# Moving the first product of each side modulation accumulation from the Vector engine to the Scalar engine in the fast feed-forward layers

A Trainium2 kernel in raw Bass, reviewed for correctness before it was run.

## The reference

~~~python
import math
import jax, jax.numpy as jnp
from jax import lax
import numpy as np
D_MODEL = 1024
BATCH = 1
SEQ = 512
DEPTH = 2
CTX_LEN = 256
GRID_W = 64
N_MOD = 9
ATTN_WIDTH = 512
CONV_WIDTH = 256
FOURIER_WIDTH = 256
MIX_WIDTH = ATTN_WIDTH + CONV_WIDTH + FOURIER_WIDTH
N_HEADS = 4
HEAD_DIM = 64
V_DIM = 2 * HEAD_DIM
QK_WIDTH = N_HEADS * 2 * HEAD_DIM
V_WIDTH = N_HEADS * V_DIM
ATTN_IN = 2 * QK_WIDTH + V_WIDTH
CONV_IN = 2 * CONV_WIDTH
IN_WIDTH = ATTN_IN + CONV_IN + FOURIER_WIDTH
CONV_K = 31
FOURIER_GROUPS = 4
FOURIER_GDIM = FOURIER_WIDTH // FOURIER_GROUPS
D_FF = 2816
ROPE_BASE = 10000.0
ROT_AXIS = HEAD_DIM // 2
Q_BLOCK = 128
EPS = 1e-6
kernel_name = "hybrid_diffattn_conformer_fnet_macaron_dit"
def rmsnorm(x, g):
    xf = x.astype(jnp.float32)
    y = xf * lax.rsqrt(jnp.mean(xf * xf, axis=-1, keepdims=True) + EPS)
    return (y * g.astype(jnp.float32)).astype(x.dtype)
def modulate(h, shift, scale):
    return h * (1 + scale) + shift
def swiglu(h, wg, wu, wd):
    return (jax.nn.silu(h @ wg) * (h @ wu)) @ wd
def axial_rope_tables(n):
    rows = n // GRID_W
    row = jnp.broadcast_to(jnp.arange(rows)[:, None], (rows, GRID_W)).reshape(-1)
    col = jnp.broadcast_to(jnp.arange(GRID_W)[None, :], (rows, GRID_W)).reshape(-1)
    inv = ROPE_BASE ** (-jnp.arange(0, ROT_AXIS, 2, dtype=jnp.float32) / ROT_AXIS)
    ang_r = row.astype(jnp.float32)[:, None] * inv
    ang_c = col.astype(jnp.float32)[:, None] * inv
    shp = (n, 1, 1, ROT_AXIS // 2)
    return (jnp.cos(ang_r).reshape(shp), jnp.sin(ang_r).reshape(shp),
            jnp.cos(ang_c).reshape(shp), jnp.sin(ang_c).reshape(shp))
def rotate(x, cos, sin):
    x1, x2 = jnp.split(x, 2, axis=-1)
    return jnp.concatenate([x1 * cos - x2 * sin, x2 * cos + x1 * sin], axis=-1)
def apply_axial_rope(x, rope):
    cos_r, sin_r, cos_c, sin_c = rope
    xf = x.astype(jnp.float32)
    out = jnp.concatenate([rotate(xf[..., :ROT_AXIS], cos_r, sin_r),
                           rotate(xf[..., ROT_AXIS:], cos_c, sin_c)], axis=-1)
    return out.astype(x.dtype)
def split_qkv(u):
    b, n = u.shape[0], u.shape[1]
    q = u[..., :QK_WIDTH].reshape(b, n, N_HEADS, 2, HEAD_DIM)
    k = u[..., QK_WIDTH:2 * QK_WIDTH].reshape(b, n, N_HEADS, 2, HEAD_DIM)
    v = u[..., 2 * QK_WIDTH:].reshape(b, n, N_HEADS, V_DIM)
    return q, k, v
def diff_scores_to_out(qb, k, v, lam):
    s = jnp.einsum('bhiqd,bhikd->bhiqk', qb, k, preferred_element_type=jnp.float32) * (HEAD_DIM ** -0.5)
    p = jax.nn.softmax(s, axis=-1)
    p_diff = p[:, :, 0] - lam * p[:, :, 1]
    return jnp.einsum('bhqk,bhkd->bhqd', p_diff.astype(v.dtype), v)
def diff_head_norm(o, g_subln, lam_init):
    o = rmsnorm(o, g_subln) * (1.0 - lam_init)
    return o.reshape(o.shape[0], o.shape[1], V_WIDTH)
def diff_attention(u_lat, u_ctx, lam, lam_init, g_subln, rope, need_ctx_out):
    b, n = u_lat.shape[0], u_lat.shape[1]
    q_l, k_l, v_l = split_qkv(u_lat)
    q_c, k_c, v_c = split_qkv(u_ctx)
    q_l = apply_axial_rope(q_l, rope)
    k_l = apply_axial_rope(k_l, rope)
    q_l = q_l.transpose(0, 2, 3, 1, 4)
    k_l = k_l.transpose(0, 2, 3, 1, 4)
    q_c = q_c.transpose(0, 2, 3, 1, 4)
    k_c = k_c.transpose(0, 2, 3, 1, 4)
    v_l = v_l.transpose(0, 2, 1, 3)
    v_c = v_c.transpose(0, 2, 1, 3)
    k_all = jnp.concatenate([k_l, k_c], axis=3)
    v_all = jnp.concatenate([v_l, v_c], axis=2)
    nb = n // Q_BLOCK
    q_blocks = jnp.moveaxis(q_l.reshape(b, N_HEADS, 2, nb, Q_BLOCK, HEAD_DIM), 3, 0)
    o = lax.map(lambda qb: diff_scores_to_out(qb, k_all, v_all, lam), q_blocks)
    o = o.transpose(1, 0, 3, 2, 4).reshape(b, n, N_HEADS, V_DIM)
    o_lat = diff_head_norm(o, g_subln, lam_init)
    o_ctx = None
    if need_ctx_out:
        oc = diff_scores_to_out(q_c, k_c, v_c, lam).transpose(0, 2, 1, 3)
        o_ctx = diff_head_norm(oc, g_subln, lam_init)
    return o_lat, o_ctx
def conformer_conv(u, w_dw, b_dw, g_ln, b_ln, w_pw, b_pw):
    a, gate = jnp.split(u, 2, axis=-1)
    y = a * jax.nn.sigmoid(gate)
    y = lax.conv_general_dilated(y, w_dw[:, None, :], window_strides=(1,),
                                 padding=[(CONV_K // 2, CONV_K // 2)],
                                 dimension_numbers=('NWC', 'WIO', 'NWC'),
                                 feature_group_count=CONV_WIDTH) + b_dw
    yf = y.astype(jnp.float32)
    mu = jnp.mean(yf, axis=-1, keepdims=True)
    var = jnp.mean(jnp.square(yf - mu), axis=-1, keepdims=True)
    yf = (yf - mu) * lax.rsqrt(var + EPS) * g_ln.astype(jnp.float32) + b_ln.astype(jnp.float32)
    y = jax.nn.silu(yf).astype(u.dtype)
    return y @ w_pw + b_pw
def fourier_mix(u, w_f, b_f):
    b, n = u.shape[0], u.shape[1]
    uf = u.astype(jnp.float32).reshape(b, n, FOURIER_GROUPS, FOURIER_GDIM)
    f = jnp.fft.fft2(uf, axes=(1, 3), norm='ortho').real
    f = f.reshape(b, n, FOURIER_WIDTH).astype(u.dtype)
    return f @ w_f + b_f
def ffn_sublayer(s, m, i, g, wg, wu, wd):
    h = modulate(rmsnorm(s, g), m[3 * i], m[3 * i + 1])
    return s + 0.5 * m[3 * i + 2] * swiglu(h, wg, wu, wd)
def hybrid_layer(x, ctx, mod_x, mod_c, p, lam_init, rope, need_ctx_out):
    mx = jnp.split(mod_x, N_MOD, axis=-1)
    mc = jnp.split(mod_c, N_MOD, axis=-1)
    x = ffn_sublayer(x, mx, 0, p['g_ffn1'], p['w1g'], p['w1u'], p['w1d'])
    ctx = ffn_sublayer(ctx, mc, 0, p['g_ffn1'], p['w1g'], p['w1u'], p['w1d'])
    h = modulate(rmsnorm(x, p['g_mix']), mx[3], mx[4])
    hc = modulate(rmsnorm(ctx, p['g_mix']), mc[3], mc[4])
    u = h @ p['w_in']
    uc = hc @ p['w_in']
    lam = (jnp.exp(jnp.sum(p['lq1'].astype(jnp.float32) * p['lk1'].astype(jnp.float32)))
           - jnp.exp(jnp.sum(p['lq2'].astype(jnp.float32) * p['lk2'].astype(jnp.float32)))
           + lam_init)
    a_lat, a_ctx = diff_attention(u[..., :ATTN_IN], uc[..., :ATTN_IN], lam, lam_init,
                                  p['g_subln'], rope, need_ctx_out)
    conv_args = (p['w_dw'], p['b_dw'], p['g_cln'], p['b_cln'], p['w_pw'], p['b_pw'])
    conv_lat = conformer_conv(u[..., ATTN_IN:ATTN_IN + CONV_IN], *conv_args)
    four_lat = fourier_mix(u[..., ATTN_IN + CONV_IN:], p['w_f'], p['b_f'])
    y = jnp.concatenate([a_lat, conv_lat, four_lat], axis=-1) @ p['w_out']
    x = x + mx[5] * y
    if need_ctx_out:
        conv_ctx = conformer_conv(uc[..., ATTN_IN:ATTN_IN + CONV_IN], *conv_args)
        four_ctx = fourier_mix(uc[..., ATTN_IN + CONV_IN:], p['w_f'], p['b_f'])
        yc = jnp.concatenate([a_ctx, conv_ctx, four_ctx], axis=-1) @ p['w_out']
        ctx = ctx + mc[5] * yc
        ctx = ffn_sublayer(ctx, mc, 2, p['g_ffn2'], p['w2g'], p['w2u'], p['w2d'])
    x = ffn_sublayer(x, mx, 2, p['g_ffn2'], p['w2g'], p['w2u'], p['w2d'])
    return x, ctx
def setup_inputs(seed: int = 0) -> dict:
    key = jax.random.key(seed)
    ks = jax.random.split(key, 40)
    f32 = jnp.float32
    def nrm(k, shape, scale):
        return jax.random.normal(k, shape, f32) * scale
    def gain(k, shape):
        return 1.0 + 0.02 * jax.random.normal(k, shape, f32)
    L = DEPTH
    return {
        "x": nrm(ks[0], (BATCH, SEQ, D_MODEL), 1.0),
        "c": nrm(ks[1], (BATCH, D_MODEL), 1.0),
        "ctx": nrm(ks[2], (BATCH, CTX_LEN, D_MODEL), 1.0),
        "c_ctx": nrm(ks[3], (D_MODEL,), 1.0),
        "w_ada": nrm(ks[4], (L, D_MODEL, N_MOD * D_MODEL), 0.5 * D_MODEL ** -0.5),
        "b_ada": nrm(ks[5], (L, N_MOD * D_MODEL), 0.01),
        "g_ffn1": gain(ks[6], (L, D_MODEL)),
        "g_mix": gain(ks[7], (L, D_MODEL)),
        "g_ffn2": gain(ks[8], (L, D_MODEL)),
        "w_ffn1_gate": nrm(ks[9], (L, D_MODEL, D_FF), D_MODEL ** -0.5),
        "w_ffn1_up": nrm(ks[10], (L, D_MODEL, D_FF), D_MODEL ** -0.5),
        "w_ffn1_down": nrm(ks[11], (L, D_FF, D_MODEL), D_FF ** -0.5),
        "w_ffn2_gate": nrm(ks[12], (L, D_MODEL, D_FF), D_MODEL ** -0.5),
        "w_ffn2_up": nrm(ks[13], (L, D_MODEL, D_FF), D_MODEL ** -0.5),
        "w_ffn2_down": nrm(ks[14], (L, D_FF, D_MODEL), D_FF ** -0.5),
        "w_in": nrm(ks[15], (L, D_MODEL, IN_WIDTH), D_MODEL ** -0.5),
        "lambda_q1": nrm(ks[16], (L, HEAD_DIM), 0.1),
        "lambda_k1": nrm(ks[17], (L, HEAD_DIM), 0.1),
        "lambda_q2": nrm(ks[18], (L, HEAD_DIM), 0.1),
        "lambda_k2": nrm(ks[19], (L, HEAD_DIM), 0.1),
        "g_subln": gain(ks[20], (L, V_DIM)),
        "w_dw": nrm(ks[21], (L, CONV_K, CONV_WIDTH), CONV_K ** -0.5),
        "b_dw": nrm(ks[22], (L, CONV_WIDTH), 0.01),
        "g_conv_ln": gain(ks[23], (L, CONV_WIDTH)),
        "b_conv_ln": nrm(ks[24], (L, CONV_WIDTH), 0.01),
        "w_pw": nrm(ks[25], (L, CONV_WIDTH, CONV_WIDTH), CONV_WIDTH ** -0.5),
        "b_pw": nrm(ks[26], (L, CONV_WIDTH), 0.01),
        "w_fourier": nrm(ks[27], (L, FOURIER_WIDTH, FOURIER_WIDTH), FOURIER_WIDTH ** -0.5),
        "b_fourier": nrm(ks[28], (L, FOURIER_WIDTH), 0.01),
        "w_out": nrm(ks[29], (L, MIX_WIDTH, D_MODEL), MIX_WIDTH ** -0.5),
        "g_final": gain(ks[30], (D_MODEL,)),
    }
def reference(x, c, ctx, c_ctx, w_ada, b_ada, g_ffn1, g_mix, g_ffn2,
              w_ffn1_gate, w_ffn1_up, w_ffn1_down, w_ffn2_gate, w_ffn2_up, w_ffn2_down,
              w_in, lambda_q1, lambda_k1, lambda_q2, lambda_k2, g_subln,
              w_dw, b_dw, g_conv_ln, b_conv_ln, w_pw, b_pw, w_fourier, b_fourier,
              w_out, g_final):
    n = x.shape[1]
    rope = axial_rope_tables(n)
    for l in range(DEPTH):
        lam_init = 0.8 - 0.6 * math.exp(-0.3 * l)
        mod_x = (jax.nn.silu(c) @ w_ada[l] + b_ada[l])[:, None, :]
        mod_c = (jax.nn.silu(c_ctx) @ w_ada[l] + b_ada[l])[None, None, :]
        p = dict(g_ffn1=g_ffn1[l], g_mix=g_mix[l], g_ffn2=g_ffn2[l],
                 w1g=w_ffn1_gate[l], w1u=w_ffn1_up[l], w1d=w_ffn1_down[l],
                 w2g=w_ffn2_gate[l], w2u=w_ffn2_up[l], w2d=w_ffn2_down[l],
                 w_in=w_in[l], lq1=lambda_q1[l], lk1=lambda_k1[l],
                 lq2=lambda_q2[l], lk2=lambda_k2[l], g_subln=g_subln[l],
                 w_dw=w_dw[l], b_dw=b_dw[l], g_cln=g_conv_ln[l], b_cln=b_conv_ln[l],
                 w_pw=w_pw[l], b_pw=b_pw[l], w_f=w_fourier[l], b_f=b_fourier[l],
                 w_out=w_out[l])
        x, ctx = hybrid_layer(x, ctx, mod_x, mod_c, p, lam_init, rope,
                              need_ctx_out=(l < DEPTH - 1))
    return rmsnorm(x, g_final)
_drawn_inputs = setup_inputs
def setup_inputs(seed=0):
    import zlib
    import numpy as np
    out = dict(_drawn_inputs(seed))
    spreads = {}
    factors = {'b_ada': 3.601,
     'g_ffn1': 8.0,
     'g_mix': 8.0,
     'g_ffn2': 8.0,
     'lambda_q1': 2.947,
     'lambda_k1': 4.965,
     'lambda_q2': 6.335,
     'lambda_k2': 64.0,
     'g_subln': 53.634,
     'b_dw': 64.0,
     'g_conv_ln': 64.0,
     'b_conv_ln': 64.0,
     'b_pw': 64.0,
     'b_fourier': 64.0,
     'g_final': 7.822}
    for name, (base, spread) in spreads.items():
        noise = np.random.default_rng([zlib.crc32(name.encode()), seed]).standard_normal(out[name].shape)
        drawn = base * np.exp(spread * noise) if base else spread * noise
        out[name] = __import__('jax').numpy.asarray(drawn.astype(out[name].dtype))
    for name, factor in factors.items():
        out[name] = (out[name] * factor).astype(out[name].dtype)
    return out
~~~

## The kernel before

This version passed the check below.

Parts that the change does not touch are left out, as marked.

~~~python
import math
from contextlib import ExitStack
import numpy as np
import concourse.bass as bass
from concourse import mybir
DEPTH = 2
D = 1024
LAT, CTX = 512, 256
TOK = LAT + CTX
KD = D // 128
FF = 2816
GW = 256
NG = FF // GW
HEADS = 4
HD = 64
QKW = 512
CONVW = 256
TAPS = 31
HALF = TAPS // 2
INW = 2304
EPS = 1e-6
GRID_W = 64
RAWS = 2
LOOPS = (NG - 3) // 2
CHUNK = 512
CHUNKS = 12
RING_START = 4
TILE = 2048
LINE = HALF + LAT + HALF + CTX + HALF
BOTH = ((0, LAT), (LAT, CTX))
ONLY_LAT = ((0, LAT),)
C_LAT = HALF
C_CTX = HALF + LAT + HALF
ROW = {}
# ... lines 35 to 39 left out
NROW = _at
NADA = 9 * D // 512
FIRST_BLOCKS = (0, 1, 2, 3, 4, 5)
BEFORE, BETWEEN = FIRST_BLOCKS[:4], FIRST_BLOCKS[4:]
SIDE_GROUPS = ({g: (0, 6 + g) for g in range(NG)}, {g: (1, g - 1) if g else (0, NADA - 1) for g in range(NG - 1)},
               {g: (1, 9 + g) for g in range(NG - 2)}, {})
PAIRS = 3
RING_GAP = 2
FIRST_EVENT, SECOND_EVENT, LAST_EVENT = 4, 4, 1
FAST = (0, 1, 2)
HN = TOK // 2
HK = KD // 2
PRODUCTS = (1, 6, 5, 7, 2, 3, 4)
SUM_OF = {5: 0, 6: 1, 3: 2}
T_ORDER = (6, 5, 7, 4)
T_OF = {5: 0, 6: 1, 7: 2, 4: 3}
SUM_NUMBER = {5: 1, 6: 2, 7: 3, 3: 4}
def segs_of(norm):
    return ONLY_LAT if norm >= 5 else BOTH
PIECES = ((0, LAT, 0), (LAT, CTX, 1), (0, LAT // 2, 0), (LAT // 2, LAT // 2, 0))
# ... lines 60 to 89 left out
T_LAG, O_LAG, OT_LAG = 2, 3, 9
BATCH = 4
# ... lines 92 to 102 left out
OUT_ORDER = (2, 3, 0, 1)
class Plan:
# ... lines 105 to 150 left out
    def ada(self, blocks):
        def bank(i):
            return (self.bank + i) % 8 if blocks is BETWEEN else None
        for n, b in enumerate(blocks):
# ... lines 155 to 157 left out
            if b == 3:
                self.tile(("G", 0, 0))
# ... lines 160 to 165 left out
    def halved_tile(self, w, f, g):
        self.tile((w, f, g), split=False)
        for p in PRODUCTS:
            self.part((w, f, g, p), 1)
    def down_tile(self, f, g):
        self.tile(("D", f, g), split=False)
# ... lines 172 to 195 left out
    def fast_ffn(self, f):
        after = (1, 3, 4)[f]
        if f:
            self.tile(("G", f, 0))
        for key in (("U", f, 0), ("G", f, 1), ("U", f, 1)):
            self.tile(key)
# ... lines 202 to 240 left out
    def ffn(self, f):
# ... lines 242 to 262 left out
        if f:
            self.tile(("G", f, 0))
        self.tile(("U", f, 0))
        gate_up(0)
        for g in range(1, NG):
            self.tile(("G", f, g))
            self.tile(("U", f, g))
            self.tile(("D", f, g - 1))
            gate_up(g)
            down(g - 1)
        self.tile(("D", f, NG - 1))
# ... lines 274 to 281 left out
    def mix(self, l):
# ... lines 283 to 285 left out
        for v in range(2):
            self.tile(("K", l, v))
# ... lines 288 to 292 left out
        for c in range(2):
            self.tile(("conv", l, c))
# ... lines 295 to 298 left out
        for v in range(2):
            self.tile(("Q", l, v))
# ... lines 301 to 304 left out
        for v in range(2):
            self.tile(("V", l, v))
# ... lines 307 to 309 left out
        self.tile(("four", l))
# ... lines 311 to 313 left out
        for k in ("C", "S"):
            self.tile((k, l), split=False)
# ... lines 316 to 351 left out
        for v in range(4):
            self.tile(("out", l, v))
# ... lines 354 to 374 left out
POOL_SPLITS = {1: (("K", 0, 0), ("K", 0, 1)), 2: (("U", 1, 0),), 3: (("G", 2, 0), ("U", 2, 0)),
               4: (("K", 1, 0), ("K", 1, 1)), 5: (("U", 3, 0),)}
POOL_TILES = [key for keys in POOL_SPLITS.values() for key in keys]
def trunk(nc, a):
    F, R = mybir.dt.float32, mybir.dt.float32r
    ALU, ACT, AX = mybir.AluOpType, mybir.ActivationFunctionType, mybir.AxisListType
    plan = Plan()
    ctx = ExitStack()
    with ctx:
# ... lines 384 to 418 left out
        E = (used[0] + 31) // 32 * 32
        N = E + 16 * S3
# ... lines 421 to 490 left out
        ps = ctx.enter_context(nc.psum_tensor("ps", [128, 8, 512], F))
        pflat = ps[:].rearrange("p b n -> p (b n)")
        def sem(name):
            return ctx.enter_context(nc.semaphore(name))
# ... lines 495 to 553 left out
        rounds = [LOOPS]
        def lin(value, key, g, it):
            v = value(key(g))
            if it is None:
# ... lines 558 to 631 left out
        NORM_OF = (0, 2, 3, 5)
        side_list = [(f, g) for f in range(2 * DEPTH) for g in SIDE_GROUPS[f]]
        def side_number(key):
            return side_list.index(key)
        def streams(key):
            l, b = SIDE_GROUPS[key[0]][key[1]]
            return 1 if l == DEPTH - 1 and b >= 10 else 2
        def side_ops(key):
            return KD * sum(streams(k) for k in side_list[:side_number(key)])
        def side_end_number(key):
# ... lines 642 to 688 left out
        def _(sp):
# ... lines 690 to 711 left out
            def release(key):
# ... lines 713 to 716 left out
                if old[0] not in ("C", "S"):
                    sp.wait_ge(w_split, released(old))
                else:
                    wait_products(sp, plan.lastuse[old])
            def paired(key):
                return key[0] == "D" and key[1] in FAST and key[2] < NG - 1
# ... lines 723 to 736 left out
            def in_loop(key, it):
# ... lines 738 to 743 left out
                sp.dma_start(ffn_dst(key), ffn_source(key[1], k, it * (2 * GW) + row))\
                    .then_inc(raw_landed[plan.raw[key] % RAWS], 16)
            def side(f, n, ks, it=None):
                if n not in SIDE_GROUPS[f]:
                    return
                (l, b), vs = SIDE_GROUPS[f][n], streams((f, n))
                for k in ks:
                    old = (f, n) if k >= 2 else side_list[side_number((f, n)) - 1] if side_number((f, n)) else None
                    if old is not None:
                        done = side_ops(old) + streams(old) * (k - 1 if k >= 2 else KD - 1 + k)
                        sp.wait_ge(side_summed, done if it is None else it * (2 * KD * vs) + done)
                    col = 512 * b if it is None else bass.ds(it * 1024 + 512 * b, 512)
                    src = a["w_ada"][l, 128 * k:128 * k + 128, 512 * b:512 * b + 512] if it is None \
                        else a["w_ada"][l, 128 * k:128 * k + 128, col]
                    sp.dma_start(side_raw[k % 2][:], src).then_inc(side_landed[k % 2], 16)
            def pair_loads(f, x, it=None):
                a_, b_ = x - 2, x - 1
# ... lines 761 to 839 left out
        def _(pool):
# ... lines 841 to 848 left out
            made = [0]
            def step(ins):
                ins.then_inc(pool_step, 1)
                made[0] += 1
            def settle():
# ... lines 854 to 922 left out
        VECTORS = ((NROW, vstage[:, 0, :]), (NROW, vstage[:, 1, :]), (128, tapstage[:]), (3 * KD, vstage[:, 2, :]))
# ... lines 924 to 931 left out
        def _(pe):
# ... lines 933 to 975 left out
            def ffn(f):
# ... lines 977 to 1063 left out
                def side(of, g, it=None):
# ... lines 1065 to 1067 left out
                    vs = streams((f, of(g)))
                    pe.wait_ge(side_summed, lin(lambda x: side_ops((f, of(x))) + KD * vs, lambda x: x, g, it))
                    wait_bank(pe, key, g, it)
                    rows = side_acc[:].rearrange("p v (j q n) -> p q (v j) n", q=4, n=32)
# ... lines 1072 to 1292 left out
            def attention(l):
# ... lines 1294 to 1300 left out
                for i in attention_steps(l):
# ... lines 1302 to 1333 left out
                    if 0 <= i - O_LAG < len(us):
# ... lines 1335 to 1337 left out
                        wait_bank(pe, ("O", l, u))
                        ks = range(6) if s == 0 else range(4, 6)
                        for k in ks:
                            last = mm(ps[:, 7, 0:128], pT[:, u % 2, k if s == 0 else k - 4, :],
                                      vN[:, k, 128 * h:128 * h + 128], start=(k == ks[0]), stop=(k == 5), skip_group_check=True)
                        last.then_inc(products, 1)
                    if 0 <= i - T_LAG < len(us) and us[i - T_LAG][1] == 0:
# ... lines 1345 to 1387 left out
        def _(act):
            steps = [0]
            def split(key, g=None, it=None):
                k0 = key if g is None else key(g)
                wait_landed(act, key, g, it)
                if plan.prior[k0] is not None:
                    prior = lambda k: number(plan.prior[k])
                    act.wait_ge(products, prior(k0) if g is None else lin(prior, key, g, it))
                act_fn(in_ring(w_hi, k0), raw_of(k0)[:], ACT.Copy).then_inc(w_hi_done, 1)
            def split_part(w, f, p, g, it=None):
                key = lambda x: (w, f, x, p)
                if p == (0 if w == "D" else 1):
                    wait_landed(act, lambda x: (w, f, x), g, it)
                if w != "D" and p in SUM_NUMBER:
                    act.wait_ge(sums_made, lin(lambda x: sums_number(x[:3], SUM_NUMBER[p]), key, g, it))
                if plan.prior[key(g)] is not None:
                    act.wait_ge(products, lin(lambda x: number(plan.prior[x]), key, g, it))
                act_fn(ring_part(w_hi, key(g)), part_source(key(g)), ACT.Copy).then_inc(w_hi_done, 1)
            def square(q, s, j):
                o, n = PIECES[s][:2]
                wait_freed(act, x_written(q, j, s))
                if j >= 3:
                    act.wait_ge(squares_added, addcount(q, s, j - 2))
                act_fn(sqsum[:, o:o + n] if j == 0 else sq[:, j % 2, o:o + n], xT[:, j, o:o + n], ACT.Square)\
                    .then_inc(sq_done, 1)
            def root(q, s):
                o, n = PIECES[s][:2]
                key = ("stat", q, s)
                wait_products(act, key)
                act_fn(std[:, o:o + n], pt(key, n), ACT.Sqrt, bias=epsc[:], scale=1.0 / D).then_inc(bank_free[bank_of(key)], 1)
            def high(q, s, js=range(KD)):
                o, n, v = PIECES[s]
                for j in js:
                    act.wait_ge(t_done, hcount(q, j, s))
                    act_fn(h_hi[:, j, o:o + n], tn[:, j % 2, o:o + n], ACT.Identity,
                           bias=mod[:, q // 3, 24 * (q % 3) + j, v:v + 1], scale=1.0).then_inc(h_hi_done, 1)
            def ada(blocks):
                for b in blocks:
                    if b == 0:
                        for s, j in square_order(0):
                            square(0, s, j)
                    if b == 2:
                        take_vector(0, vcol[:, 0, :])
                        take_vector(1, vcol[:, 1, :])
                        take_vector(2, wdw[:])
                    if b == 3:
                        for s in seg_order(0):
                            root(0, s)
                    key = ("ada", 0, b)
                    if b == 3:
                        split(("G", 0, 0))
                    wait_products(act, key)
                    n = FIRST_BLOCKS.index(b)
                    if n >= 2:
                        wait_products(act, ("adaT", 0, FIRST_BLOCKS[n - 2]))
                    act_fn(part[:, n % 2, :], pt(key), ACT.Copy).then_inc(bank_free[bank_of(key)], 1)
            def ffn(f, nxt):
                ss = segs_of(NORM_OF[f])
                def hidden(g, it=None):
                    pieces = sorted(last_slots(f)) if g == 0 else range(len(ss))
                    for c in range(2):
                        for s, (o, n) in [(s, PIECES[s][:2]) for s in pieces]:
                            wait_products(act, lambda x: ("g", f, x, c, s), g, it)
                            act_fn(sil[:, c, o:o + n], pt(("g", f, g, c, s), n), ACT.Silu)\
                                .then_inc(bank_free[bank_of(("g", f, g, c, s))], 1)
                        wait_freed(act, lambda x: ("u", f, x, c, pieces[-1]), g, it)
                        if g == 0:
                            wait_freed(act, ("u", f, 0, c, pieces[0]))
                        last_o = ss[-1][0] + ss[-1][1]
                        act_fn(hid_hi[:, g % 2, c, 0:last_o], prod[:, c, 0:last_o], ACT.Copy).then_inc(hid_hi_done, 1)
                def groups(g, it=None):
                    hidden(g, it)
                    split(lambda x: ("G", f, x), g + 1, it)
                    split(lambda x: ("U", f, x), g + 1, it)
                    split(lambda x: ("D", f, x), g, it)
                def taken(w, p, dst, g, it=None):
                    key = lambda x: (w + "p", f, x, p)
                    wait_products(act, key, g, it)
                    act_fn(dst, pt(key(g), HN), ACT.Copy).then_inc(bank_free[bank_of(key(g))], 1)
                def silu(slot, g, it=None):
                    place = slots_of(sil)[:, slot, :]
                    act_fn(place, place, ACT.Silu).then_inc(sil_done, 1)
                def gate_taken(p, g, it=None):
                    taken("G", p, slots_of(sil)[:, 2 if p == 1 else 1, :], g, it)
                def up_taken(p, g, it=None):
                    taken("U", p, pair_prod[g % 2][:, 2 if p == 1 else 1, :], g, it)
                def gate_corner(g, it=None):
                    act.wait_ge(corner_done, lin(lambda x: 2 * group_number(f, x) + 1, lambda x: x, g, it))
                    silu(3, g, it)
                    key = lambda x: ("Gp", f, x, 2)
                    wait_products(act, key, g, it)
                    act_fn(slots_of(sil)[:, 0, :], pt(key(g), HN), ACT.Silu).then_inc(bank_free[bank_of(key(g))], 1)
                def gate_rest(g, it=None):
                    wait_freed(act, lambda x: ("Gp", f, x, 3), g, it)
                    silu(1, g, it)
                    wait_freed(act, lambda x: ("Gp", f, x, 4), g, it)
                    silu(2, g, it)
                def hid_high(g, it=None):
# ... lines 1486 to 1489 left out
                    for c in range(2):
# ... lines 1491 to 1494 left out
                            for s in range(2):
                                wait_freed(act, ("u", f, 1, c, s))
                        src = slots_of(sil) if g == 1 else pair_prod[g % 2]
                        act_fn(pair_hi[g % 2][:, 2 * c:2 * c + 2, :], src[:, 2 * c:2 * c + 2, :], ACT.Copy).then_inc(hid_hi_done, 1)
                def std_silu(g, c):
                    for s in range(2):
                        o, n = PIECES[s][:2]
                        key = ("g", f, g, c, s)
                        if g == 1:
                            wait_freed(act, ("u", f, 0, c, s))
                        wait_products(act, key)
                        act_fn(sil[:, c, o:o + n], pt(key, n), ACT.Silu).then_inc(bank_free[bank_of(key)], 1)
                def first_hidden():
                    for c in range(2):
                        std_silu(0, c)
                    split(("U", f, 1))
                    for c in range(2):
                        for s in range(2):
                            wait_freed(act, ("u", f, 0, c, s))
                        act_fn(slots_of(even_hi)[:, 2 * c:2 * c + 2, :], slots_of(prod)[:, 2 * c:2 * c + 2, :], ACT.Copy)\
                            .then_inc(hid_hi_done, 1)
                def token_high():
                    act.wait_ge(t_made, 4 * f + 4)
                    for p in T_ORDER:
                        n = T_OF[p]
                        act_fn(t_hi[:, n], t_sum[:, n], ACT.Copy).then_inc(t_high, 1)
                def parts(w, ps_, g, it=None):
                    for p in ps_:
                        split_part(w, f, p, g, it)
                def pair(x, it=None):
                    y, z, last = x + 1, x + 2, x == NG - 1
                    parts("D", (3,), x - 2, it)
                    if x > 2:
                        hid_high(x - 1, it)
                    else:
                        act.wait_ge(hid_ready, hid_number(f, 1))
                    gate_taken(1, x, it)
                    parts("D", (0, 1), x - 1, it)
                    gate_taken(5, x, it)
                    parts("D", (2, 3), x - 1, it)
                    gate_corner(x, it)
                    parts("U", (1, 6), x, it)
                    gate_rest(x, it)
                    parts("U", (5, 7, 2, 3, 4), x, it)
                    if last:
                        parts("D", range(4), x)
                        up_taken(1, x)
                        up_taken(5, x)
                        split(nxt[0])
                        hid_high(x)
                        return
                    parts("G", (1, 6, 5, 7, 2), y, it)
                    up_taken(1, x, it)
                    parts("G", (3, 4), y, it)
                    up_taken(5, x, it)
                    parts("U", (1, 6, 5, 7), y, it)
                    hid_high(x, it)
                    gate_taken(1, y, it)
                    parts("U", (2, 3), y, it)
                    gate_taken(5, y, it)
                    parts("U", (4,), y, it)
                    parts("G", (1,), z, it)
                    gate_corner(y, it)
                    parts("G", (6, 5), z, it)
                    gate_rest(y, it)
                    parts("G", (7,), z, it)
                    up_taken(1, y, it)
                    parts("G", (2, 3), z, it)
                    up_taken(5, y, it)
                    parts("G", (4,), z, it)
                    parts("D", (0, 1, 2), x, it)
                if f in FAST:
                    split(("G", f, 1))
                    first_hidden()
                    std_silu(1, 0)
                    token_high()
                    parts("G", (1, 6, 5, 7), 2)
                    std_silu(1, 1)
                    hid_high(1)
                    parts("G", (2, 3, 4), 2)
                    parts("D", (0, 1, 2), 0)
                    pair(2)
                    rounds[0] = PAIRS
                    with act.Fori(0, PAIRS) as it:
                        pair(4, it)
# ... lines 1580 to 1613 left out
            def mix(l):
                ms = mix_segs(l)
                ns = len(ms)
                def copy(key, dst, n, scale=1.0):
                    wait_products(act, key)
                    act_fn(dst, pt(key, n), ACT.Copy, scale=scale).then_inc(bank_free[bank_of(key)], 1)
                nt = sum(n for _, n in ms) // 128
                def sigmoids(c):
# ... lines 1622 to 1665 left out
                wait_products(act, key)
                act_fn(cvar[:, 0:nt], pt(key, nt), ACT.Identity, bias=epsc[:], scale=1.0 / CONVW).then_inc(bank_free[bank_of(key)], 1)
                copy_z(1)
                for j in range(2):
# ... lines 1670 to 1672 left out
                for s, (o, n) in enumerate(ms):
                    ao = 0 if s == 0 else C_CTX - HALF
                    wait_freed(act, ("cb", l, s))
                    for c in range(2):
                        act_fn(acc[:, c, ao:ao + n], acc[:, c, ao:ao + n], ACT.Silu,
                               bias=vcol[:, l, b0 + c:b0 + c + 1], scale=vcol[:, l, g0 + c:g0 + c + 1]).then_inc(cs_done, 1)
                def biased(kind, name, chunk0, p, s):
                    o, n = ms[s]
# ... lines 1681 to 1683 left out
                    act_fn(h_hi[:, chunk0 + p, o:o + n], pt(key, n), ACT.Identity,
                           bias=vcol[:, l, col:col + 1], scale=1.0).then_inc(mix_hi_done, 1)
                for p in range(2):
                    for s in range(ns):
# ... lines 1688 to 1694 left out
                def copy_p(u, half):
# ... lines 1696 to 1698 left out
                    act_fn(pT[:, u % 2, k0:k0 + n, :], ps[:, 6, 0:128 * n].rearrange("p (k n) -> p k n", k=n),
                           ACT.Copy).then_inc(bank_free[6], 1)
                def exponent(i, st):
                    h, s, t = us[i]
# ... lines 1703 to 1708 left out
                    else:
                        dst = dst[:, 0:CTX]
                        src = ps[:, 2 * mine[0] + st, 0:CTX]
                    act_fn(dst, src, ACT.Exp, bias=nb[:, i % 2, st:st + 1], scale=1.0,
                           accum_out=esum[:, i % 16, st:st + 1]).then_inc(exp_done, 1)
                def square_o(u):
# ... lines 1715 to 1718 left out
                def head_high(u):
                    h, s, t = us[u]
                    o = ms[s][0] + 128 * t
                    wait_products(act, ("OT", l, u))
                    act_fn(h_hi[:, h, o:o + 128], pt(("OT", l, u), 128), ACT.Copy, scale=gsub[:, l:l + 1]).then_inc(head_hi_done, 1)
                for i in range(len(us) + OT_LAG):
                    if 0 <= i - OT_LAG < len(us):
# ... lines 1726 to 1758 left out
            def take_vector(i, dst):
                wait_products(act, ("vec", i))
                act_fn(dst, ps[:, bank_of(("vec", i)), 0:VECTORS[i][0]], ACT.Copy).then_inc(bank_free[bank_of(("vec", i))], 1)
            take_vector(3, ccol[:].rearrange("p i k -> p (i k)"))
            act.wait_ge(pool_const, 2)
            wait_freed(act, ("vec", 3))
            act.wait_ge(pad_zeroed, 1)
            for v in range(2):
                act_fn(cpad[:, :, v], ccol[:, v, :], ACT.Silu).then_inc(cpad_ready, 1)
                act_fn(ccol[:, v, :], ccol[:, v, :], ACT.Silu).then_inc(cpad_ready, 1)
            ada(BEFORE)
            act.wait_ge(lam_dot, 1)
# ... lines 1771 to 1782 left out
            for i, t in enumerate(OUT_ORDER):
                if i >= 2:
                    act.wait_ge(out_landed[i % 2], 16 * (i // 2))
                for half in range(2):
                    key = ("xout", t, half)
                    wait_products(act, key)
                    act_fn(onat[:, i % 2, 512 * half:512 * half + 512], pt(key), ACT.Copy)\
                        .then_inc(bank_free[bank_of(key)], 1)
        dve_ = nc.vector
        tt, stt = dve_.tensor_tensor, dve_.scalar_tensor_tensor
        @block.vector
        def _(dve):
            steps = [0]
            def step(ins):
                ins.then_inc(dve_step, 1)
                steps[0] += 1
                return steps[0]
# ... lines 1800 to 1809 left out
            def over_rms(q, s):
                o, n = PIECES[s][:2]
                wait_freed(dve, ("stat", q, s))
                step(dve_.reciprocal(rstd[:, o:o + n], std[:, o:o + n]))
                settle()
            def scaled(q, s, js=range(KD)):
                o, n, v = PIECES[s]
                for j in js:
                    if j >= 2:
                        dve.wait_ge(h_ready, hcount(q, j - 2, s))
                    stt(out=tn[:, j % 2, o:o + n], in0=xT[:, j, o:o + n], scalar=amul[:, q // 3, q % 3, j, v:v + 1],
                        in1=rstd[:, o:o + n], op0=ALU.mult, op1=ALU.mult).then_inc(t_done, 1)
                    if j:
# ... lines 1823 to 1825 left out
            def low(q, s, j):
                o, n, v = PIECES[s]
                dve.wait_ge(h_hi_done, hcount(q, j, s))
                stt(out=h_lo[:, j, o:o + n], in0=tn[:, j % 2, o:o + n], scalar=mod[:, q // 3, 24 * (q % 3) + j, v:v + 1],
                    in1=h_hi[:, j, o:o + n].bitcast(F), op0=ALU.add, op1=ALU.subtract).then_inc(h_ready, 1)
            def ada(blocks):
                for b in blocks:
                    key = ("adaT", 0, b)
                    wait_products(dve, key)
                    dve_.tensor_copy(mod[:, 0, 4 * b:4 * b + 4, :],
                                     ps[:, bank_of(key), 0:8].rearrange("p (j v) -> p j v", v=2)).then_inc(bank_free[bank_of(key)], 1)
                    if b == 1:
                        over_rms(0, 1)
                        over_rms(0, 0)
                        split(("G", 0, 0))
                for b in blocks:
                    wait_freed(dve, ("adaT", 0, b))
            def shift_scale(l, i):
                m = slice(24 * i, 24 * i + 16)
                vs = 1 if l == DEPTH - 1 and i == 2 else 2
                for v in range(vs):
                    step(tt(mod[:, l, m, v], mod[:, l, m, v], vcol[:, l, m], ALU.add))
                settle()
                g0 = ROW[("g_ffn1", "g_mix", "g_ffn2")[i]][0]
                for v in range(vs):
                    step(stt(out=amul[:, l, i, :, v], in0=mod[:, l, 24 * i + 8:24 * i + 16, v], scalar=1.0,
                             in1=vcol[:, l, g0:g0 + KD], op0=ALU.add, op1=ALU.mult))
                settle()
            def gates(l, i, a_=0, b_=KD):
                m = slice(24 * i + 16 + a_, 24 * i + 16 + b_)
                vs = 1 if l == DEPTH - 1 and i else 2
                for v in range(vs):
                    step(tt(mod[:, l, m, v], mod[:, l, m, v], vcol[:, l, m], ALU.add))
                settle()
                step(dve_.tensor_scalar(gate[:, l, i, a_:b_, 0:vs], mod[:, l, m, 0:vs], 1.0 if i == 1 else 0.5, None, ALU.mult))
                settle()
            def ffn(f):
                ss = segs_of(NORM_OF[f])
                i = 2 * (f % 2)
                def side(n, ks, it=None):
                    if n not in SIDE_GROUPS[f]:
                        return
                    vs, number_ = streams((f, n)), side_number((f, n))
                    def counted(value, step_):
                        return value if it is None else it * step_ + value
                    for k in ks:
                        dve.wait_ge(side_landed[k % 2], counted(64 * number_ + 16 * (k // 2 + 1), 128))
                        for v in range(vs):
                            c = ccol[:, v, k:k + 1]
                            if k == 0:
                                ins = dve_.tensor_scalar(side_acc[:, v, :], side_raw[0][:], c, None, ALU.mult)
                            else:
                                dve.wait_ge(side_summed, counted(side_ops((f, n)) + vs * (k - 1) + v + 1, 2 * KD * vs))
                                ins = stt(out=side_acc[:, v, :], in0=side_raw[k % 2][:], scalar=c, in1=side_acc[:, v, :],
                                          op0=ALU.mult, op1=ALU.add)
                            ins.then_inc(side_summed, 1)
                def side_end(n, it=None):
                    if n not in SIDE_GROUPS[f]:
                        return
                    of = lambda x: ("side", f, x)
                    (l, b), vs = SIDE_GROUPS[f][n], streams((f, n))
                    wait_products(dve, of, n, it)
                    done = side_number((f, n))
                    if done:
                        dve.wait_ge(side_done, done if it is None else it * 2 + done)
                    dve_.transpose(side_col[:].rearrange("p j n -> p (j n)")[:, 0:128 * vs], ps[:, bank_of(of(n)), 0:128 * vs])\
                        .then_inc(bank_free[bank_of(of(n))], 1)
                    wait_freed(dve, of, n, it)
                    at_ = 4 * b if it is None else it * 8 + 4 * b
                    dve_.tensor_copy(mod[:, l, bass.ds(at_, 4), 0:vs],
                                     side_col[:, 0:4 * vs, 0].rearrange("p (v j) -> p j v", v=vs)).then_inc(side_done, 1)
                def hidden(g, it=None):
                    pieces = sorted(last_slots(f)) if g == 0 else range(len(ss))
                    for c in range(2):
                        n0 = 2 * NG * f + 2 * g + c + 1
                        if n0 > 2:
                            dve.wait_ge(hid_ready, n0 - 2 if it is None else it * 4 + (n0 - 2))
                        for s, (o, n) in [(s, PIECES[s][:2]) for s in pieces]:
                            wait_freed(dve, lambda x: ("g", f, x, c, s), g, it)
                            wait_products(dve, lambda x: ("u", f, x, c, s), g, it)
                            tt(prod[:, c, o:o + n], sil[:, c, o:o + n], pt(("u", f, g, c, s), n), ALU.mult)\
                                .then_inc(bank_free[bank_of(("u", f, g, c, s))], 1)
                        dve.wait_ge(hid_hi_done, n0 if it is None else it * 4 + n0)
                        e = ss[-1][0] + ss[-1][1]
                        tt(hid_lo[:, g % 2, c, 0:e], prod[:, c, 0:e], hid_hi[:, g % 2, c, 0:e].bitcast(F), ALU.subtract)\
                            .then_inc(hid_ready, 1)
                def add(g, js, it=None):
                    for j, s in down_order(len(ss)):
                        if j not in js:
                            continue
                        o, n = ss[s]
                        wait_products(dve, lambda x: ("d", f, x, j, s), g, it)
                        stt(out=xT[:, j, o:o + n], in0=pt(("d", f, g, j, s), n), scalar=gate[:, f // 2, i, j, s:s + 1],
                            in1=xT[:, j, o:o + n], op0=ALU.mult, op1=ALU.add)\
                            .then_inc(bank_free[bank_of(("d", f, g, j, s))], 1)
                def add_one(j, s):
                    o, n, v = PIECES[s]
                    key = ("d", f, NG - 1, j, s)
                    wait_products(dve, key)
                    stt(out=xT[:, j, o:o + n], in0=pt(key, n), scalar=gate[:, f // 2, i, j, v:v + 1],
                        in1=xT[:, j, o:o + n], op0=ALU.mult, op1=ALU.add).then_inc(bank_free[bank_of(key)], 1)
                def groups(g, it=None):
# ... lines 1928 to 2016 left out
                def half_add(x, js, it=None):
                    for j in js:
                        for half, pieces in ((0, ((0, HN, 0),)), (1, ((HN, LAT - HN, 0), (LAT, CTX, 1)))):
                            key = lambda y: ("d", f, y, j, half)
                            wait_products(dve, key, x, it)
                            for o, n, v in pieces:
                                at_ = o - HN * half
                                ins = stt(out=xT[:, j, o:o + n], in0=ps[:, bank_of(key(x)), at_:at_ + n],
                                          scalar=gate[:, f // 2, i, j, v:v + 1], in1=xT[:, j, o:o + n], op0=ALU.mult, op1=ALU.add)
                            ins.then_inc(bank_free[bank_of(key(x))], 1)
                def std_prod(g, c):
                    for s in range(2):
# ... lines 2029 to 2034 left out
                def pair(x, it=None):
# ... lines 2036 to 2058 left out
                    if (f, x) == (1, 2):
                        dve.wait_ge(side_done, side_number((0, NG - 1)) + 1)
                        gates(0, 2, 0, 4)
                    half_add(p, (0, 1), it)
# ... lines 2063 to 2069 left out
                    if (f, x) == (1, 2):
                        dve.wait_ge(side_done, side_number((1, 0)) + 1)
                        gates(0, 2, 4, KD)
                    side(q, (0, 1) if last else (0,), it)
                    if not last:
                        low("U", (4,), x, it)
                        weight_sum("G", y, (1, 2), it)
# ... lines 2077 to 2081 left out
                    side(q, (2, 3) if last else (1,), it)
                    if not last:
                        low("G", (6,), y, it)
                        weight_sum("G", y, (3, 4), it)
# ... lines 2086 to 2209 left out
                if SIDE_GROUPS[f]:
                    dve.wait_ge(side_done, side_number((f, max(SIDE_GROUPS[f]))) + 1)
                shift_scale(q // 3, q % 3)
                first, second = seg_order(q)
# ... lines 2214 to 2220 left out
            def mix(l):
# ... lines 2222 to 2261 left out
                def tap(c, i):
# ... lines 2263 to 2275 left out
                    else:
                        ins.then_inc(acc_ready, 1)
                def both_taps(a, b):
                    for i in range(a, b):
# ... lines 2280 to 2320 left out
                for s, (o, n) in enumerate(ms):
# ... lines 2322 to 2325 left out
                    for c in range(2):
# ... lines 2327 to 2330 left out
                        else:
                            ins.then_inc(bank_free[bank_of(key)], 1)
                for s, (o, n) in enumerate(ms):
                    ao = 0 if s == 0 else C_CTX - HALF
# ... lines 2335 to 2339 left out
                    for c in range(2):
# ... lines 2341 to 2343 left out
                        else:
                            ins.then_inc(bank_free[bank_of(key)], 1)
                for p in range(2):
                    for s in range(ns):
# ... lines 2348 to 2372 left out
                def take_o(u):
                    wait_products(dve, ("O", l, u))
                    dve_.tensor_copy(onorm[:, u % 8, :], ps[:, 7, 0:128]).then_inc(bank_free[7], 1)
                def head_low(u):
                    h, s, t = us[u]
# ... lines 2378 to 2416 left out
                scaled(q, second)
            dve_.memset(cpad[:], 0.0).then_inc(pad_zeroed, 1)
            def take_tokens(s):
                o, n = BOTH[s]
                for j in range(KD):
                    key = ("xin", s, j)
                    wait_products(dve, key)
                    dve_.tensor_copy(xT[:, j, o:o + n], pt(key, n)).then_inc(bank_free[bank_of(key)], 1)
            def lambda_dots():
                dve.wait_ge(const_landed, 16 * 3)
                for l in range(DEPTH):
                    for i in range(2):
# ... lines 2429 to 2432 left out
                        if l == DEPTH - 1 and i == 1:
                            ins.then_inc(lam_dot, 1)
                        else:
                            step(ins)
# ... lines 2437 to 2466 left out
LAM_INIT = [0.8 - 0.6 * math.exp(-0.3 * l) for l in range(DEPTH)]
SEED = float(0x5F3759DF)
SWAP = [(i + 16) % 32 for i in range(32)]
SMALL = ("dft_cos", "dft_sin", "dft_cos_ctx", "dft_sin_ctx")
# ... lines 2471 to 2497 left out
WEIGHTS = ("x", "ctx", "w_ada", "w_ffn1_gate", "w_ffn1_up", "w_ffn1_down", "w_ffn2_gate", "w_ffn2_up", "w_ffn2_down",
           "w_in", "w_pw", "w_fourier", "w_out")
def kernel(**inputs):
# ... lines 2501 to 2512 left out
    a = {k: nc.dram_tensor(f"in_{k}", v.shape, mybir.dt.from_np(v.dtype), kind="ExternalInput").ap() for k, v in arr.items()}
    a["out"] = nc.dram_tensor("out_0", (1, LAT, D), mybir.dt.float32, kind="ExternalOutput").ap()
# ... lines 2515 to 2518 left out
~~~

## The change

Each side group builds a block of the modulation vector as eight scaled additions of `w_ada` chunks into `side_acc`. The change takes the opening product (k = 0, a plain scaled copy) off the busy Vector engine. It is issued as an `ACT.Copy` with a per-partition scale, in slots of the Scalar engine's `pair` schedule. The Vector engine keeps the additions k = 1 to 7, and the `side_summed` numbering is left as it was, so the DMA and TensorE waits stay unchanged.

~~~diff
--- before.py
+++ after.py
@@ -1442,8 +1442,23 @@
                         wait_products(act, ("adaT", 0, FIRST_BLOCKS[n - 2]))
                     act_fn(part[:, n % 2, :], pt(key), ACT.Copy).then_inc(bank_free[bank_of(key)], 1)
             def ffn(f, nxt):
                 ss = segs_of(NORM_OF[f])
+                def side_first(n, it=None):
+                    if n not in SIDE_GROUPS[f]:
+                        return
+                    vs, number_ = streams((f, n)), side_number((f, n))
+                    def counted(value, step_):
+                        return value if it is None else it * step_ + value
+                    if number_:
+                        old = side_list[number_ - 1]
+                        wait_products(act, ("side",) + old) if it is None \
+                            else wait_products(act, lambda x: ("side", f, x), old[1], it)
+                    act.wait_ge(side_landed[0], counted(64 * number_ + 16, 128))
+                    if number_:
+                        act.wait_ge(side_summed, counted(side_ops((f, n)), 2 * KD * vs))
+                    for v in range(vs):
+                        act_fn(side_acc[:, v, :], side_raw[0][:], ACT.Copy, scale=ccol[:, v, 0:1]).then_inc(side_summed, 1)
                 def hidden(g, it=None):
                     pieces = sorted(last_slots(f)) if g == 0 else range(len(ss))
                     for c in range(2):
                         for s, (o, n) in [(s, PIECES[s][:2]) for s in pieces]:
@@ -1527,20 +1542,23 @@
                     if x > 2:
                         hid_high(x - 1, it)
                     else:
                         act.wait_ge(hid_ready, hid_number(f, 1))
+                    side_first(x - 2, it)
                     gate_taken(1, x, it)
                     parts("D", (0, 1), x - 1, it)
                     gate_taken(5, x, it)
                     parts("D", (2, 3), x - 1, it)
                     gate_corner(x, it)
                     parts("U", (1, 6), x, it)
                     gate_rest(x, it)
                     parts("U", (5, 7, 2, 3, 4), x, it)
+                    side_first(x - 1, it)
                     if last:
                         parts("D", range(4), x)
                         up_taken(1, x)
                         up_taken(5, x)
+                        side_first(x)
                         split(nxt[0])
                         hid_high(x)
                         return
                     parts("G", (1, 6, 5, 7, 2), y, it)
@@ -1867,19 +1885,15 @@
                         return
                     vs, number_ = streams((f, n)), side_number((f, n))
                     def counted(value, step_):
                         return value if it is None else it * step_ + value
-                    for k in ks:
+                    for k in [k for k in ks if k]:
                         dve.wait_ge(side_landed[k % 2], counted(64 * number_ + 16 * (k // 2 + 1), 128))
                         for v in range(vs):
                             c = ccol[:, v, k:k + 1]
-                            if k == 0:
-                                ins = dve_.tensor_scalar(side_acc[:, v, :], side_raw[0][:], c, None, ALU.mult)
-                            else:
-                                dve.wait_ge(side_summed, counted(side_ops((f, n)) + vs * (k - 1) + v + 1, 2 * KD * vs))
-                                ins = stt(out=side_acc[:, v, :], in0=side_raw[k % 2][:], scalar=c, in1=side_acc[:, v, :],
-                                          op0=ALU.mult, op1=ALU.add)
-                            ins.then_inc(side_summed, 1)
+                            dve.wait_ge(side_summed, counted(side_ops((f, n)) + vs * (k - 1) + v + 1, 2 * KD * vs))
+                            stt(out=side_acc[:, v, :], in0=side_raw[k % 2][:], scalar=c, in1=side_acc[:, v, :],
+                                op0=ALU.mult, op1=ALU.add).then_inc(side_summed, 1)
                 def side_end(n, it=None):
                     if n not in SIDE_GROUPS[f]:
                         return
                     of = lambda x: ("side", f, x)
~~~

## The check

The check is the build for the chip, then a run in the instruction-level simulator with its race detector on. The run must end, and the outputs must be finite and agree with the reference within bounds. The ways it can end:

A. it passes
B. a data race: two accesses to the same memory (SBUF, PSUM or DRAM) that nothing orders, a PSUM bank conflict among them
C. a semaphore race: a wait that different increments can meet, or an increment or clear that is not ordered with a wait and can change what the wait sees
D. deadlock or hang: instructions wait on each other for ever, whether the build finds the cycle, the simulator stops, or the run times out
E. NaN or inf turns up in an output or on the way
F. wrong values: finite, but they differ from the reference by more than the check allows
G. a read of memory that was never written or still holds another tile's data, or an access out of bounds
H. the build refuses the kernel: no space, an operand or instruction that the hardware rules do not allow, or a check of the builder such as low-precision accumulation
I. the chip stops the program with an error

## The review, before the run

**`side_summed` has two incrementing engines (highest risk).** Before, all 8·vs increments of a group came from the Vector engine in program order, so each value named one instruction. Now Scalar gives the first vs and Vector the remaining 7·vs, while the waits keep their old numbers.

Take a two-stream group, with S = `side_ops((f, n))`:
- Scalar v=0 brings the count to S+1. Scalar v=1 adds another.
- Vector k=1, v=0 waits for `side_ops + vs*(k-1) + v + 1` = S+1. That needs only Scalar v=0. It then increments.
- Vector k=1, v=1 waits for S+2. This can be met by Scalar v=0 plus Scalar v=1, or by Scalar v=0 plus Vector's own k=1, v=0.

In the second case nothing orders Vector's read and write of `side_acc[:, 1, :]` after Scalar's write of it. Scalar v=1 was issued right behind v=0, so real timing probably favours the right order. No wait guarantees it.

SP has the same ambiguity. Its k=2 load waits for S + vs·1 = S+2 before overwriting `side_raw[0]`, and Scalar v=1 may still be reading that buffer.

From S+4 on, the count needs all four contributions, so later waits are sound. With one stream (f=2, g≥1) every value is unambiguous. Both streams are live for all of f=0, all of f=1 and (2, 0).

**Could another wait separate them?** In the loop, `side(q, (0,))` and `side(q, (1,))` are apart on Vector. A weight step between them may wait on a Scalar split issued after `side_first(x - 1)`, which would hide the problem there. In the last pair the call is `side(q, (0, 1) if last else (0,), it)`. With k=0 dropped, k=1 runs with only `side_landed[1]` and `side_summed` in front of it. Scalar's next work after `side_first(x - 1)` there is `parts("D", range(4), x)`, and no shown Vector wait on it precedes k=1. Group 9 has two streams for f=0 and f=1. This place deserves the least trust. n=10 has the same exposure; its Vector code is not shown.

**Reuse of `side_acc` across groups.** TensorE reads it for the previous group. Scalar waits for that product through `wait_products(act, ("side",) + old)` and for `side_summed` ≥ S. This is safe. Scalar's increments also cannot run ahead of the previous group's.

**Trip counts.** `side_first` covers 0, 1 in pair(2), then 2..7 over `PAIRS` = 3 trips, and 8, 9, 10 if pair(10) follows. Missing groups return early. `side_landed[0]` gets four loads of 16 per group, so 64·number+16, stepped by 128 per pair, is right. `2*KD*vs` per trip is right, since the loop groups share one vs.

**`lin` on the previous group.** For n=2 it uses groups 1, 3, 5, the first of them outside the loop. It needs pair(2) to issue as many products as a loop trip. That is plausible, because other priors reach back the same way.

**Deadlock.** `side_first(x - 1)` waits for group x−2's product. On Vector, the p group appears to finish before `low("U", (4,), x)`, and Scalar has issued that split by then. `side_first(x)` comes before `hid_high(x)`. If Vector finished q's additions only after the low hidden part, this would lock, but the shown order puts q's steps early. Some risk remains in SP's unseen load order.

**`ccol`.** Scalar wrote it itself with `cpad_ready` increments. Later waits on TensorE and Vector should order those writes well before pair(2).

**Operand rules and numerics.** `ACT.Copy` with an AP scale is already used in `head_high`. One fp32 multiply gives the same kind of result. All operands are in SBUF, so no PSUM bank is added.

The `side_summed` suspicion is not closed by any line shown. The ambiguous wait comes before the unsafe access, so a semaphore report is likelier to come first than a data race report.

Chances: A 11%, B 15%, C 60%, D 8%, E 1%, F 2%, G 1%, H 2%, I 0%.

Forecast: C.

## The result

The version failed with a semaphore race.

~~~text
SemaphoreRace: SP (I-438) waits for semaphore $151 side_summed >= 146, which can be met by Activation (I-14856) (incremented it to 145), Activation (I-14857) (incremented it to 146) and also by Activation (I-14856) (incremented it to 145), DVE (I-18858) (incremented it to 147): on hardware the wait may pass after either.
~~~

## The repair

A later version passed the same check. Against the failing version:

~~~diff
--- before.py
+++ after.py
@@ -1884,19 +1884,20 @@
                     if n not in SIDE_GROUPS[f]:
                         return
                     vs, number_ = streams((f, n)), side_number((f, n))
                     def counted(value, step_):
                         return value if it is None else it * step_ + value
                     for k in [k for k in ks if k]:
                         dve.wait_ge(side_landed[k % 2], counted(64 * number_ + 16 * (k // 2 + 1), 128))
                         for v in range(vs):
                             c = ccol[:, v, k:k + 1]
-                            dve.wait_ge(side_summed, counted(side_ops((f, n)) + vs * (k - 1) + v + 1, 2 * KD * vs))
+                            made = vs if k == 1 else vs * (k - 1) + v + 1
+                            dve.wait_ge(side_summed, counted(side_ops((f, n)) + made, 2 * KD * vs))
                             stt(out=side_acc[:, v, :], in0=side_raw[k % 2][:], scalar=c, in1=side_acc[:, v, :],
                                 op0=ALU.mult, op1=ALU.add).then_inc(side_summed, 1)
                 def side_end(n, it=None):
                     if n not in SIDE_GROUPS[f]:
                         return
                     of = lambda x: ("side", f, x)
                     (l, b), vs = SIDE_GROUPS[f][n], streams((f, n))
                     wait_products(dve, of, n, it)
                     done = side_number((f, n))
~~~

## Why

**Which wait failed.** For f=0 every group has two streams, so each group takes 16 increments of `side_summed`. `side_ops` of group 9 is 9 · 16 = 144. SP's k=2 load of that group waits for `done = side_ops(old) + streams(old) * (k - 1 ...)` = 144 + 2 · 1 = 146. No other SP side load has that number: the k=0 and k=1 loads of group 9 wait for 142 and 144, and the k=3 load for 148. So I-438 belongs to the load that refills `side_raw[0]`, and 146 is meant to say that both k=0 products are done.

**Who can make 146.** The change gives the two k=0 increments to Scalar: `act_fn(side_acc[:, v, :], side_raw[0][:], ACT.Copy, scale=ccol[:, v, 0:1]).then_inc(side_summed, 1)`. In the run these are I-14856 (to 145) and I-14857 (to 146).

The Vector addition for k=1, v=0 waits for `side_ops((f, n)) + vs * (k - 1) + v + 1` = 145, then increments. Scalar's v=0 alone meets that wait. I-18858, the next increment, came third in the run and made 147. Nothing holds it behind I-14857, so it could have made 146 itself. The message lists exactly these two sets.

Before the change all 16 increments came from Vector in program order, so each value named one instruction. The numbers were kept while a second engine began to contribute.

**How far it reaches.** Vector's i-th addition (counting from 0) waits for S + 1 + i, where S is the group's base. Scalar v=0 plus Vector's own i earlier additions reach exactly that. The count alone would therefore let all 14 additions run without Scalar's v=1. The first waits that need every contribution are those for S + 16: TensorE's, SP's for the next group's k=1 load, and Scalar's before the next group's first product.

The early passes are unsafe. SP could overwrite `side_raw[0]` while Scalar's v=1 copy still reads it. Vector's k=1, v=1 could read `side_acc[:, 1, :]` before Scalar writes it.

**The repair.** `made = vs if k == 1 else vs * (k - 1) + v + 1` makes Vector's first addition wait for S + 2 instead of S + 1. No Vector increment of the group can precede it, so S + 2 means both Scalar copies. From there the count again follows one engine in order.

SP's 146 then has one meaning, although SP's line is untouched. The v=1 number at k=1 does not change (it was S + 2 already), but its meaning becomes unambiguous because v=0 stands before it. With one stream, `made` is 1 as before.

This is a cure and not a silencing. It adds the missing order between Scalar's second copy and everything that counts past it. The placing of the three `side_first` calls, its `wait_products` on the previous group and its `side_landed[0]` wait were not altered, and the later version passed.

**Not settled.** The same arithmetic holds for earlier two-stream groups, yet the number in the message is group 9's. In the last pair Vector runs `side(q, (0, 1) if last else (0,), it)`, so k=1 follows with no weight work between, which fits. Whether lines left out order the earlier groups, or the checker simply met this wait first, is not shown. No run shows wrong data.

## On a chip

It could do harm: the Trainium skill's "Trainium Architecture — The Big Picture" says the engines run in parallel and synchronise only through semaphores, so SP could refill `side_raw[0]` under Scalar's second copy, and Vector could add into stale `side_acc[:, 1, :]`. By the timings in "ScalarE: Activation LUTs" and "VectorE: DVE Perf Modes", back-to-back 512-element copies with a pointer scale finish about 610 ns apart, and a 512-element fp32 `tensor_tensor` takes 691 ns, so if `scalar_tensor_tensor` costs about the same and Vector is already waiting, the right order would win only narrowly. That is reasoning from pages and code; no chip run is shown.

## The review in hindsight

The review was right. The deciding step was writing S+1 and S+2 as sets of contributors: "Vector k=1, v=0 waits for … S+1. That needs only Scalar v=0." From there it found SP's k=2 wait at S+2, and it singled out the last pair and group 9, which is the group whose number the message gives. It also reasoned correctly that the ambiguous wait precedes the unsafe access, which favoured C over B.

One step was wrong: "From S+4 on, the count needs all four contributions, so later waits are sound." It assumed that Vector's k=1 additions cannot both be done, and k=2 begun, without Scalar's v=1. Vector's k=1, v=1 can pass at S+2 on Scalar v=0 plus its own v=0 and make S+3. Then k=2, v=0 can pass at S+3 and make S+4. Continuing the sum with the same formula shows the shortfall of one carried up to S+15, so that only the waits for S+16 (TensorE's, and SP's and Scalar's for the next group) need every contribution. The slip did not affect the forecast, but it understated how much of the group the count alone leaves unordered.

## What to carry to other kernels

When part of a counted sequence moves to another engine, the old wait values may no longer name single instructions. For each wait, list every set of increments that can reach the value, and carry a shortfall forward until some wait really needs every contributor. At the hand-over, check whether the second engine's first instruction waits for all of the first engine's increments; here correcting that one number also cleared a wait on a third engine.
